# A change to a kernel

A Trainium2 kernel in Tile. Each change is traced through the code before it is run; then its result is given, and at the end why.

## The inputs

From the reference program:

~~~python
D_MODEL = 1024
BATCH = 1
SEQ = 2048
DEPTH = 1
CHUNK = 64
Q_BLOCK = 128
N_MIXERS = 2
EPS = 1e-6
NEG_INF = -1e30
N_MEM = 256
MEM_HEADS = 4
MEM_HEAD_DIM = 64
MEM_WIDTH = MEM_HEADS * MEM_HEAD_DIM
POOL_WINDOWS = (2, 4, 8, 16)
POOL_GROUPS = len(POOL_WINDOWS)
POOL_GROUP_DIM = 192
POOL_WIDTH = POOL_GROUPS * POOL_GROUP_DIM
MLA_HEADS = 6
QK_NOPE = 128
QK_ROPE = 64
V_HEAD = 128
Q_LORA = 384
KV_LORA = 256
MLA_WIDTH = MLA_HEADS * V_HEAD
ROPE_THETA = 10000.0
MIX_WIDTH = POOL_WIDTH + MEM_WIDTH
POOL_IN = POOL_WIDTH + MEM_WIDTH + MIX_WIDTH
MLA_IN = Q_LORA + KV_LORA + QK_ROPE + MEM_WIDTH + MIX_WIDTH
N_POOL_LAYERS = (DEPTH + N_MIXERS - 1) // N_MIXERS
N_MLA_LAYERS = DEPTH // N_MIXERS
kernel_name = "hybrid_pool_mla_memory_trunk"
_drawn_inputs = setup_inputs
def setup_inputs(seed: int = 0) -> dict:
    key = jax.random.key(seed)
    ks = jax.random.split(key, 20)
    f32 = jnp.float32
    def nrm(k, shape, fan_in):
        return jax.random.normal(k, shape, f32) * (fan_in ** -0.5)
    def gain(k, shape):
        return 1.0 + 0.02 * jax.random.normal(k, shape, f32)
    x = jax.random.normal(ks[0], (BATCH, SEQ, D_MODEL), f32)
    mem = jax.random.normal(ks[1], (BATCH, N_MEM, D_MODEL), f32)
    start = jax.random.randint(ks[2], (BATCH, 1), 0, 4096, dtype=jnp.int32)
    positions = (start + jnp.arange(SEQ, dtype=jnp.int32)[None, :]).astype(jnp.int32)
    return {
        "x": x,
        "mem": mem,
        "positions": positions,
        "norm_g": gain(ks[3], (DEPTH, D_MODEL)),
        "mem_norm_g": gain(ks[4], (D_MODEL,)),
        "w_mem_kv": nrm(ks[5], (DEPTH, D_MODEL, 2 * MEM_WIDTH), D_MODEL),
        "w_out": nrm(ks[6], (DEPTH, MIX_WIDTH, D_MODEL), MIX_WIDTH),
        "pool_w_in": nrm(ks[7], (N_POOL_LAYERS, D_MODEL, POOL_IN), D_MODEL),
        "pool_w_group": nrm(ks[8], (N_POOL_LAYERS, POOL_GROUPS, POOL_GROUP_DIM, POOL_GROUP_DIM), POOL_GROUP_DIM),
        "pool_scale": gain(ks[9], (N_POOL_LAYERS, POOL_WIDTH)),
        "mla_w_in": nrm(ks[10], (N_MLA_LAYERS, D_MODEL, MLA_IN), D_MODEL),
        "mla_q_norm_g": gain(ks[11], (N_MLA_LAYERS, Q_LORA)),
        "mla_w_uq": nrm(ks[12], (N_MLA_LAYERS, Q_LORA, MLA_HEADS * (QK_NOPE + QK_ROPE)), Q_LORA),
        "mla_kv_norm_g": gain(ks[13], (N_MLA_LAYERS, KV_LORA)),
        "mla_w_ukv": nrm(ks[14], (N_MLA_LAYERS, KV_LORA, MLA_HEADS * (QK_NOPE + V_HEAD)), KV_LORA),
        "final_norm_g": gain(ks[15], (D_MODEL,)),
    }
def setup_inputs(seed=0):
    import zlib
    import numpy as np
    out = dict(_drawn_inputs(seed))
    spreads = {}
    factors = {'norm_g': 5.063, 'mem_norm_g': 27.433, 'pool_scale': 21.235, 'final_norm_g': 8.17}
    for name, (base, spread) in spreads.items():
        noise = np.random.default_rng([zlib.crc32(name.encode()), seed]).standard_normal(out[name].shape)
        drawn = base * np.exp(spread * noise) if base else spread * noise
        out[name] = __import__('jax').numpy.asarray(drawn.astype(out[name].dtype))
    for name, factor in factors.items():
        out[name] = (out[name] * factor).astype(out[name].dtype)
    return out
~~~

## The kernel

This version passes the check below.

~~~python
from contextlib import ExitStack
import concourse.bass as bass
import concourse.tile as tile
from concourse import mybir
from concourse.masks import make_identity
from concourse._compat import with_exitstack
F32 = mybir.dt.float32
F32R = mybir.dt.float32r
BF16 = mybir.dt.bfloat16
AF = mybir.ActivationFunctionType
ALU = mybir.AluOpType
AX = mybir.AxisListType
P = 128
D = 1024
S = 2048
KT = D // P
BT = 512
NB = S // BT
QT = BT // P
NMEM = 256
GD = 192
NJ = 6
WINDOWS = (2, 4, 8, 16)
HALO = 16
EPS = 1e-6
def _split(nc, hi, lo, src, hi_eng):
    if hi_eng == "pool":
        nc.gpsimd.tensor_scalar(hi, src, 1.0, 1.0, ALU.mult, ALU.mult)
    elif hi_eng == "act":
        nc.scalar.copy(hi, src)
    else:
        nc.vector.tensor_copy(hi, src)
    nc.vector.tensor_tensor(out=lo, in0=src, in1=hi.bitcast(F32), op=ALU.subtract)
def _mm3(nc, ps, ahi, alo, bhi, blo, start, stop):
    nc.tensor.matmul(ps, lhsT=ahi, rhs=bhi, start=start, stop=False)
    nc.tensor.matmul(ps, lhsT=ahi, rhs=blo, start=False, stop=False)
    nc.tensor.matmul(ps, lhsT=alo, rhs=bhi, start=False, stop=stop)
@with_exitstack
def trunk(ctx, tc, x, xT, mem, memT, norm_g, mem_norm_g, w_mem, w_out, w_in, w_uT, w_g, p_scale, final_g,
          cinv, out):
    nc = tc.nc
    pool = lambda name, bufs, **kw: ctx.enter_context(tc.tile_pool(name=name, bufs=bufs, **kw))
    const = pool("const", 1)
    raw = pool("raw", 4)
    whl = pool("whl", 3)
    big = pool("big", 1)
    hp = pool("hp", 8)
    zp = pool("zp", 2)
    sgp = pool("sgp", 2)
    att = pool("att", 2)
    small = pool("small", 4)
    ps_mm = pool("ps_mm", 4, space=bass.MemoryType.PSUM)
    ps_s = pool("ps_s", 2, space=bass.MemoryType.PSUM)
    ps_t = pool("ps_t", 2, space=bass.MemoryType.PSUM)
    dram = pool("dram", 1, space=bass.MemoryType.DRAM)
    wga = hp.tile([P, D], F32, name="h")[:, :4 * GD].rearrange("p (l a e) -> p l a e", l=2, a=2)
    wgb = hp.tile([P, D], F32, name="h")[:, :2 * GD].rearrange("p (a e) -> p a e", a=2)
    psc = hp.tile([P, D], F32, name="h")[:, :4 * GD]
    wus = [big.tile([P, KT, BT], F32, name=n).rearrange("p k t -> p (k t)") for n in ("bh", "bl")]
    wus = [wus[k // 5][:, (k % 5) * 6 * P:(k % 5 + 1) * 6 * P].rearrange("p (g d) -> p g d", g=6) for k in range(KT)]
    for l in range(2):
        nc.sync.dma_start(out=wga[:, l], in_=w_g[l::2, 0:128, :].rearrange("g c e -> c g e"))
        if l == 0:
            nc.sync.dma_start(out=wus[0], in_=w_uT[0])
        nc.sync.dma_start(out=wgb[64 * l:64 * l + 64], in_=w_g[l::2, 128:192, :].rearrange("g c e -> c g e"))
    nc.sync.dma_start(out=psc, in_=p_scale.rearrange("(o f) -> o f", o=1).broadcast_to([P, 4 * GD]))
    for k in range(1, KT):
        nc.sync.dma_start(out=wus[k], in_=w_uT[k])
    w_z = dram.tile([NJ, P, KT, P], F32, name="w_z")
    for k in range(KT):
        zs = whl.tile([P, 4 * GD], F32, name="wlo")
        for l in range(2):
            ps = ps_mm.tile([P, 2, GD], F32, name="mm")
            r = slice(64 * l, 64 * l + 64)
            for a in range(2):
                nc.tensor.matmul(ps[:, a, :], lhsT=wus[k][:, 2 * a + l, :], rhs=wga[:, l, a, :], start=True, stop=False)
                nc.tensor.matmul(ps[:, a, :], lhsT=wus[k][r, 4 + a, :], rhs=wgb[r, a, :], start=False, stop=True)
            by_pair = lambda t: t.rearrange("p (a l e) -> p l a e", a=2, l=2)[:, l]
            nc.vector.tensor_tensor(out=by_pair(zs), in0=ps, in1=by_pair(psc), op=ALU.mult)
        nc.scalar.dma_start(out=w_z[:, :, k, :].rearrange("j p f -> p j f"), in_=zs.rearrange("p (j f) -> p j f", f=P))
    ident = const.tile([P, P], F32, name="ident")
    make_identity(nc, ident)
    gx = const.tile([P, KT], F32, name="gx")
    nc.scalar.dma_start(out=gx, in_=norm_g)
    half = const.tile([P, QT], F32, name="half")
    nc.vector.memset(half, -0.5)
    halo = const.tile([P, NJ, HALO], F32, name="halo")
    nc.vector.memset(halo, 0.0)
    def rstd_of(ssq, n):
        v = small.tile([P, QT], F32, name="var")
        nc.vector.tensor_scalar(v[:, :n], ssq, 1.0 / D, EPS, ALU.mult, ALU.add)
        r = small.tile([P, QT], F32, name="rstd")
        nc.gpsimd.tensor_tensor(out=r[:, :n], in0=v[:, :n], in1=half[:, :n], op=ALU.pow)
        return r
    def sum_sq(src, acc):
        n = src.shape[-1]
        junk = (small.tile([P, BT], BF16, name="junk", bufs=1) if n == BT else
                zp.tile([P, D], BF16, name="rbc", bufs=1))
        nc.scalar.activation(out=junk, in_=src, func=AF.Square, accum_out=acc)
    def bcast_cols(r, n, dst):
        ps = ps_t.tile([P, BT], F32, name="pt")
        for t in range(n):
            rb = small.tile([P, P], F32, name="rb", bufs=2)
            nc.vector.tensor_copy(rb, r[:, t:t + 1].broadcast_to([P, P]))
            nc.tensor.matmul(ps[:, t * P:(t + 1) * P], lhsT=rb, rhs=ident, start=True, stop=True)
        nc.vector.tensor_copy(dst, ps[:, :n * P])
    khi = const.tile([P, 2, 2, NMEM], F32R, name="khi")
    klo = const.tile([P, 2, 2, NMEM], F32R, name="klo")
    vhi = const.tile([P, 2, 2, GD], F32R, name="vhi")
    vlo = const.tile([P, 2, 2, GD], F32R, name="vlo")
    def memory():
        gm = const.tile([P, KT], F32, name="gm")
        nc.scalar.dma_start(out=gm, in_=mem_norm_g)
        ssm = small.tile([P, 2], F32, name="ssm", bufs=1)
        for t in range(2):
            mt = raw.tile([P, D], F32, name="raw")
            nc.sync.dma_start(out=mt, in_=mem[t * P:(t + 1) * P, :])
            sum_sq(mt, ssm[:, t:t + 1])
        rm = rstd_of(ssm, 2)
        rmb = att.tile([P, NMEM], F32, name="pr", bufs=3)
        bcast_cols(rm, 2, rmb)
        nc.vector.tensor_scalar_mul(rmb, rmb, 0.125)
        mts = []
        for c in range(2):
            mt = raw.tile([P, 4, NMEM], F32, name="raw")
            nc.sync.dma_start(out=mt, in_=memT[c])
            nc.vector.tensor_tensor(out=mt, in0=mt, in1=gm[:, 4 * c:4 * c + 4].unsqueeze(2).broadcast_to([P, 4, NMEM]),
                                    op=ALU.mult)
            mts.append(mt)
        pk = [ps_mm.tile([P, NMEM], F32, name="mm") for _ in range(4)]
        for c in range(4):
            wm = raw.tile([P, 2, BT], F32, name="raw")
            nc.sync.dma_start(out=wm, in_=w_mem[c])
            for kk in range(2):
                k = 2 * c + kk
                mk = mts[k // 4][:, k % 4, :]
                for p in range(2):
                    nc.tensor.matmul(pk[p], lhsT=wm[:, kk, p * P:(p + 1) * P], rhs=mk, start=k == 0, stop=k == KT - 1)
                for t in range(2):
                    nc.tensor.matmul(pk[2 + t], lhsT=mk[:, t * P:(t + 1) * P], rhs=wm[:, kk, NMEM:], start=k == 0,
                                     stop=k == KT - 1)
        for p in range(2):
            kf = att.tile([P, NMEM], F32, name="pr", bufs=3)
            nc.vector.tensor_tensor(out=kf, in0=pk[p], in1=rmb, op=ALU.mult)
            for h in range(2):
                r, o = slice(64 * h, 64 * h + 64), slice(64 - 64 * h, 128 - 64 * h)
                _split(nc, khi[r, p, h, :], klo[r, p, h, :], kf[r], "act")
                nc.scalar.dma_start(out=khi[o, p, h, :].bitcast(F32), in_=khi[r, p, h, :].bitcast(F32))
                nc.scalar.dma_start(out=klo[o, p, h, :].bitcast(F32), in_=klo[r, p, h, :].bitcast(F32))
        for v in (vhi, vlo):
            nc.vector.memset(v[:, :, :, 64:128].bitcast(F32), 0.0)
        for t in range(2):
            vf = att.tile([P, NMEM], F32, name="pr", bufs=3)
            nc.vector.tensor_scalar_mul(vf, pk[2 + t], rm[:, t:t + 1])
            src = vf.rearrange("p (a h d) -> p a h d", a=2, h=2)
            for h in range(2):
                o = slice(h * P, h * P + 64)
                _split(nc, vhi[:, t, :, o], vlo[:, t, :, o], src[:, :, h, :], "act")
    def load_w(src, shape):
        wr = raw.tile(shape, F32, name="raw")
        nc.sync.dma_start(out=wr, in_=src)
        hi = whl.tile(shape, F32R, name="whi")
        lo = whl.tile(shape, F32R, name="wlo")
        _split(nc, hi, lo, wr, "pool")
        return hi, lo
    def load_rows(b, t, ss):
        h = hp.tile([P, D], F32, name="h")
        nc.sync.dma_start(out=h, in_=x[b * BT + t * P:b * BT + (t + 1) * P, :])
        sum_sq(h, ss[:, t:t + 1])
        return h
    def row_scale(ss):
        rb = zp.tile([P, BT], F32, name="rbc", bufs=1)
        bcast_cols(rstd_of(ss, QT), QT, rb)
        return rb
    def prep_block(b, rb):
        xh = big.tile([P, KT, BT], F32R, name="xh")
        xl = big.tile([P, KT, BT], F32R, name="xl")
        for c in range(4):
            xr = raw.tile([P, 2, BT], F32, name="raw")
            nc.sync.dma_start(out=xr, in_=xT[b, :, 2 * c:2 * c + 2, :])
            for kk in range(2):
                k = 2 * c + kk
                xk = xr[:, kk, :]
                if b == 0 and kk == 1:
                    nc.gpsimd.tensor_scalar(xk, xk, gx[:, k:k + 1], 1.0, ALU.mult, ALU.mult)
                    nc.gpsimd.tensor_tensor(out=xk, in0=xk, in1=rb, op=ALU.mult)
                else:
                    nc.vector.scalar_tensor_tensor(out=xk, in0=xk, scalar=gx[:, k:k + 1], in1=rb, op0=ALU.mult,
                                                   op1=ALU.mult)
                _split(nc, xh[:, k, :], xl[:, k, :], xr[:, kk, :], "act")
        return xh, xl
    def block(b, hs, xh, xl):
        bh = big.tile([P, KT, BT], F32R, name="bh")
        bl = big.tile([P, KT, BT], F32R, name="bl")
        def project(src):
            hi, lo = load_w(src, [P, KT, P])
            ps = ps_mm.tile([P, BT], F32, name="mm")
            for k in range(KT):
                _mm3(nc, ps, hi[:, k, :], lo[:, k, :], xh[:, k, :], xl[:, k, :], k == 0, k == KT - 1)
            return ps
        def to_branch(prod, e, cols=slice(0, BT)):
            _split(nc, bh[:, e, cols], bl[:, e, cols], prod, "act")
        mq = att.tile([P, 2, 2, BT], F32R, name="mq", bufs=1)
        sg = {}
        y = {}
        probs = {}
        pts = {}
        def mem_query(p):
            ps = project(w_in[p])
            qh = att.tile([P, BT], F32R, name="qh", bufs=1)
            ql = att.tile([P, BT], F32R, name="ql", bufs=1)
            _split(nc, qh, ql, ps, "act")
            for h in range(2):
                r, o = slice(64 * h, 64 * h + 64), slice(64 - 64 * h, 128 - 64 * h)
                nc.scalar.dma_start(out=mq[r, p, h, :].bitcast(F32), in_=qh[r].bitcast(F32))
                nc.scalar.dma_start(out=mq[o, p, h, :].bitcast(F32), in_=ql[r].bitcast(F32))
        def gate(j):
            ps = project(w_in[2 + j])
            sg[j] = sgp.tile([P, BT], F32, name="sg" if j < NJ else "sgm")
            nc.scalar.activation(out=sg[j], in_=ps, func=AF.Silu)
        def pooled(j):
            ps = project(w_z[j])
            z = zp.tile([P, HALO + BT], F32, name="z")
            N = HALO + BT
            nc.scalar.copy(z[:, :HALO], halo[:, j, :])
            nc.scalar.copy(z[:, HALO:], ps)
            if b + 1 < NB:
                nc.scalar.copy(halo[:, j, :], z[:, BT:])
            g0, g1 = (P * j) // GD, (P * j + 64) // GD
            prev, off, sums = z, 0, {}
            for g in range(g1 + 1):
                step = 1 << g
                cur = zp.tile([P, N], F32, name="win", bufs=4)
                rows = slice(0, P) if g <= g0 else slice(64, P)
                a = off + step
                nc.gpsimd.tensor_tensor(out=cur[rows, a:], in0=prev[rows, a:], in1=prev[rows, off:N - step],
                                        op=ALU.add)
                prev, off = cur, a
                sums[g] = cur
            y[j] = z, sums
        def pooled_out(j):
            z, sums = y.pop(j)
            g0, g1 = (P * j) // GD, (P * j + 64) // GD
            yt = sums[g1][:, HALO:]
            for g, rr in ([(g0, slice(0, P))] if g0 == g1 else [(g0, slice(0, 64)), (g1, slice(64, P))]):
                if b == 0:
                    e = small.tile([P, HALO], F32, name="edge")
                    nc.vector.tensor_tensor(out=e[rr], in0=sums[g][rr, HALO:2 * HALO], in1=ci[rr, j, :], op=ALU.mult)
                nc.vector.scalar_tensor_tensor(out=yt[rr], in0=sums[g][rr, HALO:], scalar=1.0 / WINDOWS[g],
                                               in1=z[rr, HALO:], op0=ALU.mult, op1=ALU.subtract)
                if b == 0:
                    nc.vector.tensor_tensor(out=yt[rr, :HALO], in0=e[rr], in1=z[rr, HALO:2 * HALO], op=ALU.subtract)
            nc.vector.tensor_tensor(out=yt, in0=yt, in1=sg[j], op=ALU.mult)
            to_branch(yt, j)
        def scores(i):
            p, t = divmod(i, QT)
            ps = ps_s.tile([P, 2, NMEM], F32, name="sc")
            for h in range(2):
                c = slice(t * P, (t + 1) * P)
                nc.tensor.matmul(ps[:, h, :], lhsT=mq[:, p, h, c], rhs=khi[:, p, h, :], start=True, stop=False)
                nc.tensor.matmul(ps[:, h, :], lhsT=mq[:, p, h, c], rhs=klo[:, p, h, :], start=False, stop=True)
            nm = small.tile([P, 2], F32, name="nm")
            nc.vector.tensor_reduce(out=nm, in_=ps, axis=AX.X, op=ALU.max, negate=True)
            pr = att.tile([P, 2, NMEM], F32, name="pr", bufs=3)
            su = small.tile([P, 2], F32, name="su")
            for h in range(2):
                nc.scalar.activation(out=pr[:, h, :], in_=ps[:, h, :], func=AF.Exp, bias=nm[:, h:h + 1],
                                     accum_out=su[:, h:h + 1])
            rc = small.tile([P, 2], F32, name="rc")
            nc.vector.reciprocal(rc, su)
            for h in range(2):
                nc.vector.tensor_scalar_mul(pr[:, h, :], pr[:, h, :], rc[:, h:h + 1])
            probs[i] = pr
        def transposes(i):
            u, v = divmod(i, 2)
            if v == 0:
                pts[u] = (att.tile([P, 4, NMEM], F32R, name="pth", bufs=1), att.tile([P, 4, NMEM], F32R, name="ptl", bufs=1))
            pr = probs.pop(i)
            ps = ps_t.tile([P, 4, P], F32, name="pt")
            for h in range(2):
                for kt in range(2):
                    nc.tensor.transpose(ps[:, 2 * h + kt, :], pr[:, h, kt * P:(kt + 1) * P], ident)
            c = slice(v * P, (v + 1) * P)
            _split(nc, pts[u][0][:, :, c], pts[u][1][:, :, c], ps, "act")
        def mix_values(u):
            p, hf = divmod(u, 2)
            th, tl = pts.pop(u)
            ps = ps_mm.tile([P, NMEM], F32, name="mm")
            for h in range(2):
                for kt in range(2):
                    w = slice(64 * h, 64 * h + P)
                    n = 2 * h + kt
                    _mm3(nc, ps, vhi[:, kt, p, w], vlo[:, kt, p, w], th[:, n, :], tl[:, n, :], n == 0, n == 3)
            c = slice(hf * NMEM, (hf + 1) * NMEM)
            pm = sg[NJ + p][:, c]
            nc.vector.tensor_tensor(out=pm, in0=ps, in1=pm, op=ALU.mult)
            to_branch(pm, NJ + p, c)
        order = [("q", 0), ("q", 1), ("g", 6), ("g", 7)]
        for j in range(NJ - 1, -1, -1):
            order += [("z", j), ("g", j)]
        for s, (kind, j) in enumerate(order):
            if s == 2 and b == 0:
                memory()
            {"q": mem_query, "g": gate, "z": pooled}[kind](j)
            if s >= 6 and kind == "z":
                pooled_out(j + 1)
            if 0 <= s - 4 < 8:
                transposes(s - 4)
            if s >= 6 and s % 2 == 0 and s < 14:
                mix_values((s - 6) // 2)
            if 0 <= s - 2 < 8:
                scores(s - 2)
            if b + 1 < NB and s >= 11:
                if s == 11:
                    ss = small.tile([P, QT], F32, name="ss")
                    nxt = []
                if s < 15:
                    nxt.append(load_rows(b + 1, s - 11, ss))
                else:
                    rb = row_scale(ss)
        pooled_out(0)
        sso = small.tile([P, 2, QT], F32, name="sso", bufs=2)
        for dh in range(2):
            cols = slice(dh * BT, (dh + 1) * BT)
            pss = [ps_mm.tile([P, BT], F32, name="mm") for _ in range(QT)]
            for group in ((3,), (2,), (1, 0)):
                ws = {c: load_w(w_out[c, dh], [P, 2, BT]) for c in group}
                for t in range(QT):
                    tk = slice(t * P, (t + 1) * P)
                    for c in group:
                        for kk in (1, 0):
                            k = 2 * c + kk
                            _mm3(nc, pss[t], bh[:, k, tk], bl[:, k, tk], ws[c][0][:, kk, :], ws[c][1][:, kk, :],
                                 k == 7, k == 0)
            if dh == 0 and b + 1 < NB:
                nxt = nxt, *prep_block(b + 1, rb)
            for t in range(QT):
                nc.vector.tensor_tensor(out=hs[t][:, cols], in0=pss[t], in1=hs[t][:, cols], op=ALU.add)
                sum_sq(hs[t][:, cols], sso[:, dh, t:t + 1])
        for t in range(QT):
            st = small.tile([P, 1], F32, name="st")
            nc.vector.tensor_tensor(out=st, in0=sso[:, 0, t:t + 1], in1=sso[:, 1, t:t + 1], op=ALU.add)
            ro = rstd_of(st, 1)
            nc.vector.scalar_tensor_tensor(out=hs[t], in0=hs[t], scalar=ro[:, 0:1], in1=gf, op0=ALU.mult,
                                           op1=ALU.mult)
            nc.scalar.dma_start(out=out[b * BT + t * P:b * BT + (t + 1) * P, :], in_=hs[t])
        return nxt if b + 1 < NB else None
    ss0 = small.tile([P, QT], F32, name="ss")
    h0 = [load_rows(0, t, ss0) for t in range(QT)]
    prep = h0, *prep_block(0, row_scale(ss0))
    ci = const.tile([P, NJ, HALO], F32, name="ci")
    nc.scalar.dma_start(out=ci, in_=cinv)
    gf = const.tile([P, D], F32, name="gf")
    nc.scalar.dma_start(out=gf, in_=final_g.rearrange("(o d) -> o d", o=1).broadcast_to([P, D]))
    for b in range(NB):
        prep = block(b, *prep)
def kernel(**inputs):
    import numpy as np
    import concourse.bacc as bacc
    from concourse.bass_utils import run_bass_kernel_spmd as run
    a = {k: np.asarray(v) for k, v in inputs.items()}
    c = np.ascontiguousarray
    x = c(a["x"][0])
    w_in = a["pool_w_in"][0]
    pw = NJ * P
    def tiles(w):
        return w.reshape(KT, P, -1, P).transpose(2, 1, 0, 3)
    ut = w_in[:, :pw].T.reshape(4, GD, KT, P)
    ua = ut[:, :P].transpose(2, 1, 0, 3)
    ub = ut[:, P:].reshape(2, 2 * 64, KT, P).transpose(2, 1, 0, 3)
    rows = np.arange(P)[:, None] + P * np.arange(NJ)[None, :]
    win = np.asarray(WINDOWS, np.float32)[rows // GD]
    cnt = np.minimum(np.arange(1, HALO + 1, dtype=np.float32)[None, None, :], win[:, :, None])
    args = {
        "x": x,
        "xT": c(x.reshape(NB, BT, KT, P).transpose(0, 3, 2, 1)),
        "mem": c(a["mem"][0]),
        "memT": c(a["mem"][0].reshape(NMEM, 2, 4, P).transpose(1, 3, 2, 0)),
        "norm_g": c(a["norm_g"][0].reshape(KT, P).T),
        "mem_norm_g": c(a["mem_norm_g"].reshape(KT, P).T),
        "w_mem": c(a["w_mem_kv"][0].reshape(4, 2, P, 2 * NMEM).transpose(0, 2, 1, 3)),
        "w_out": c(a["w_out"][0].reshape(4, 2, P, 2, BT).transpose(0, 3, 2, 1, 4)),
        "w_in": c(tiles(w_in[:, pw:])),
        "w_uT": c(np.concatenate([ua, ub], axis=2)),
        "w_g": c(a["pool_w_group"][0]),
        "p_scale": c(a["pool_scale"][0]),
        "final_g": c(a["final_norm_g"]),
        "cinv": (1.0 / cnt).astype(np.float32),
    }
    nc = bacc.Bacc("TRN2", target_bir_lowering=False, num_devices=1)
    aps = {k: nc.dram_tensor(f"in_{k}", v.shape, mybir.dt.from_np(v.dtype), kind="ExternalInput").ap()
           for k, v in args.items()}
    aps["out"] = nc.dram_tensor("out_y", (S, D), F32, kind="ExternalOutput").ap()
    with tile.TileContext(nc) as tc:
        trunk(tc, **aps)
    r = run(nc, [{f"in_{k}": v for k, v in args.items()}], core_ids=[0])
    return r.results[0]["out_y"].reshape(1, S, D)
~~~

## The check

Each version is built for the chip and then run in the instruction-level simulator with its race detector on. The run must end, and the outputs must be finite and agree with the reference within bounds. A version can fail by a data race, a semaphore race, a deadlock, NaN or inf, wrong values, a read of memory that it has not written, or a refusal by the build. The simulator fills memory that was never written with NaN and refuses most reads of bytes that still belong to an earlier tile. Tile gives a tile its slot at its first write; tiles of one tag take their slots in the order in which the code first writes them, while other ready work may be reordered; a deadlock over slots is found when the kernel is built.

## Change 1, to the kernel above

~~~diff
--- before.py
+++ after.py
@@ -53,9 +53,9 @@
     ps_s = pool("ps_s", 2, space=bass.MemoryType.PSUM)
     ps_t = pool("ps_t", 2, space=bass.MemoryType.PSUM)
     dram = pool("dram", 1, space=bass.MemoryType.DRAM)
-    wga = hp.tile([P, D], F32, name="h")[:, :4 * GD].rearrange("p (l a e) -> p l a e", l=2, a=2)
-    wgb = hp.tile([P, D], F32, name="h")[:, :2 * GD].rearrange("p (a e) -> p a e", a=2)
-    psc = hp.tile([P, D], F32, name="h")[:, :4 * GD]
+    wga = whl.tile([P, D], F32, name="wlo")[:, :4 * GD].rearrange("p (l a e) -> p l a e", l=2, a=2)
+    wgb = whl.tile([P, D], F32, name="wlo")[:, :2 * GD].rearrange("p (a e) -> p a e", a=2)
+    psc = whl.tile([P, D], F32, name="wlo")[:, :4 * GD]
     wus = [big.tile([P, KT, BT], F32, name=n).rearrange("p k t -> p (k t)") for n in ("bh", "bl")]
     wus = [wus[k // 5][:, (k % 5) * 6 * P:(k % 5 + 1) * 6 * P].rearrange("p (g d) -> p g d", g=6) for k in range(KT)]
     for l in range(2):
@@ -68,7 +68,7 @@
         nc.sync.dma_start(out=wus[k], in_=w_uT[k])
     w_z = dram.tile([NJ, P, KT, P], F32, name="w_z")
     for k in range(KT):
-        zs = whl.tile([P, 4 * GD], F32, name="wlo")
+        zs = wus[k].rearrange("p g d -> p (g d)")
         for l in range(2):
             ps = ps_mm.tile([P, 2, GD], F32, name="mm")
             r = slice(64 * l, 64 * l + 64)
@@ -77,7 +77,7 @@
                 nc.tensor.matmul(ps[:, a, :], lhsT=wus[k][r, 4 + a, :], rhs=wgb[r, a, :], start=False, stop=True)
             by_pair = lambda t: t.rearrange("p (a l e) -> p l a e", a=2, l=2)[:, l]
             nc.vector.tensor_tensor(out=by_pair(zs), in0=ps, in1=by_pair(psc), op=ALU.mult)
-        nc.scalar.dma_start(out=w_z[:, :, k, :].rearrange("j p f -> p j f"), in_=zs.rearrange("p (j f) -> p j f", f=P))
+        nc.scalar.dma_start(out=w_z[:, :, k, :].rearrange("j p f -> p j f"), in_=wus[k])
     ident = const.tile([P, P], F32, name="ident")
     make_identity(nc, ident)
     gx = const.tile([P, KT], F32, name="gx")
@@ -98,7 +98,7 @@
                 zp.tile([P, D], BF16, name="rbc", bufs=1))
         nc.scalar.activation(out=junk, in_=src, func=AF.Square, accum_out=acc)
     def bcast_cols(r, n, dst):
-        ps = ps_t.tile([P, BT], F32, name="pt")
+        ps = ps_mm.tile([P, BT], F32, name="mm")
         for t in range(n):
             rb = small.tile([P, P], F32, name="rb", bufs=2)
             nc.vector.tensor_copy(rb, r[:, t:t + 1].broadcast_to([P, P]))
@@ -112,6 +112,28 @@
         gm = const.tile([P, KT], F32, name="gm")
         nc.scalar.dma_start(out=gm, in_=mem_norm_g)
         ssm = small.tile([P, 2], F32, name="ssm", bufs=1)
+        mhl = big.tile([P, 4, 4, NMEM], F32R, name="bh")
+        for c in range(2):
+            mt = raw.tile([P, 4, NMEM], F32, name="raw")
+            nc.sync.dma_start(out=mt, in_=memT[c])
+            mh, ml = mhl[:, c], mhl[:, 2 + c]
+            for kk in range(4):
+                g = gm[:, 4 * c + kk:4 * c + kk + 1]
+                nc.scalar.mul(mh[:, kk, :], mt[:, kk, :], g)
+                nc.vector.scalar_tensor_tensor(out=ml[:, kk, :], in0=mt[:, kk, :], scalar=g,
+                                               in1=mh[:, kk, :].bitcast(F32), op0=ALU.mult, op1=ALU.subtract)
+        pk = [pl.tile([P, NMEM], F32, name=n) for pl, n in ((ps_s, "sc"), (ps_t, "pt")) for _ in range(2)]
+        for c in range(4):
+            hi, lo = load_w(w_mem[c], [P, 2, BT])
+            for kk in range(2):
+                k = 2 * c + kk
+                mh, ml = mhl[:, k // 4, k % 4, :], mhl[:, 2 + k // 4, k % 4, :]
+                for p in range(2):
+                    w = slice(p * P, (p + 1) * P)
+                    _mm3(nc, pk[p], hi[:, kk, w], lo[:, kk, w], mh, ml, k == 0, k == KT - 1)
+                for t in range(2):
+                    w = slice(t * P, (t + 1) * P)
+                    _mm3(nc, pk[2 + t], mh[:, w], ml[:, w], hi[:, kk, NMEM:], lo[:, kk, NMEM:], k == 0, k == KT - 1)
         for t in range(2):
             mt = raw.tile([P, D], F32, name="raw")
             nc.sync.dma_start(out=mt, in_=mem[t * P:(t + 1) * P, :])
@@ -120,25 +142,6 @@
         rmb = att.tile([P, NMEM], F32, name="pr", bufs=3)
         bcast_cols(rm, 2, rmb)
         nc.vector.tensor_scalar_mul(rmb, rmb, 0.125)
-        mts = []
-        for c in range(2):
-            mt = raw.tile([P, 4, NMEM], F32, name="raw")
-            nc.sync.dma_start(out=mt, in_=memT[c])
-            nc.vector.tensor_tensor(out=mt, in0=mt, in1=gm[:, 4 * c:4 * c + 4].unsqueeze(2).broadcast_to([P, 4, NMEM]),
-                                    op=ALU.mult)
-            mts.append(mt)
-        pk = [ps_mm.tile([P, NMEM], F32, name="mm") for _ in range(4)]
-        for c in range(4):
-            wm = raw.tile([P, 2, BT], F32, name="raw")
-            nc.sync.dma_start(out=wm, in_=w_mem[c])
-            for kk in range(2):
-                k = 2 * c + kk
-                mk = mts[k // 4][:, k % 4, :]
-                for p in range(2):
-                    nc.tensor.matmul(pk[p], lhsT=wm[:, kk, p * P:(p + 1) * P], rhs=mk, start=k == 0, stop=k == KT - 1)
-                for t in range(2):
-                    nc.tensor.matmul(pk[2 + t], lhsT=mk[:, t * P:(t + 1) * P], rhs=wm[:, kk, NMEM:], start=k == 0,
-                                     stop=k == KT - 1)
         for p in range(2):
             kf = att.tile([P, NMEM], F32, name="pr", bufs=3)
             nc.vector.tensor_tensor(out=kf, in0=pk[p], in1=rmb, op=ALU.mult)
@@ -176,24 +179,29 @@
         xh = big.tile([P, KT, BT], F32R, name="xh")
         xl = big.tile([P, KT, BT], F32R, name="xl")
         for c in range(4):
-            xr = raw.tile([P, 2, BT], F32, name="raw")
+            xr = (raw if b else hp).tile([P, 2, BT], F32, name="raw" if b else "h")
             nc.sync.dma_start(out=xr, in_=xT[b, :, 2 * c:2 * c + 2, :])
             for kk in range(2):
                 k = 2 * c + kk
-                xk = xr[:, kk, :]
-                if b == 0 and kk == 1:
-                    nc.gpsimd.tensor_scalar(xk, xk, gx[:, k:k + 1], 1.0, ALU.mult, ALU.mult)
-                    nc.gpsimd.tensor_tensor(out=xk, in0=xk, in1=rb, op=ALU.mult)
+                xk, hi, lo, g = xr[:, kk, :], xh[:, k, :], xl[:, k, :], gx[:, k:k + 1]
+                if rb is None:
+                    nc.scalar.mul(hi, xk, g)
+                    nc.vector.scalar_tensor_tensor(out=lo, in0=xk, scalar=g, in1=hi.bitcast(F32), op0=ALU.mult,
+                                                   op1=ALU.subtract)
                 else:
-                    nc.vector.scalar_tensor_tensor(out=xk, in0=xk, scalar=gx[:, k:k + 1], in1=rb, op0=ALU.mult,
-                                                   op1=ALU.mult)
-                _split(nc, xh[:, k, :], xl[:, k, :], xr[:, kk, :], "act")
+                    nc.vector.scalar_tensor_tensor(out=xk, in0=xk, scalar=g, in1=rb, op0=ALU.mult, op1=ALU.mult)
+                    _split(nc, hi, lo, xk, "act")
         return xh, xl
     def block(b, hs, xh, xl):
-        bh = big.tile([P, KT, BT], F32R, name="bh")
-        bl = big.tile([P, KT, BT], F32R, name="bl")
+        first = [load_w(w_in[p], [P, KT, P]) for p in range(2)]
+        if hs is None:
+            ss = small.tile([P, QT], F32, name="ss")
+            hs = [load_rows(b, t, ss) for t in range(QT)]
+            scale = row_scale(ss)
+        else:
+            scale = None
         def project(src):
-            hi, lo = load_w(src, [P, KT, P])
+            hi, lo = first.pop(0) if first else load_w(src, [P, KT, P])
             ps = ps_mm.tile([P, BT], F32, name="mm")
             for k in range(KT):
                 _mm3(nc, ps, hi[:, k, :], lo[:, k, :], xh[:, k, :], xl[:, k, :], k == 0, k == KT - 1)
@@ -209,6 +217,10 @@
             ps = project(w_in[p])
             qh = att.tile([P, BT], F32R, name="qh", bufs=1)
             ql = att.tile([P, BT], F32R, name="ql", bufs=1)
+            if scale is not None:
+                qf = zp.tile([P, HALO + BT], F32, name="win", bufs=4)[:, :BT]
+                nc.vector.tensor_tensor(out=qf, in0=ps, in1=scale, op=ALU.mult)
+                ps = qf
             _split(nc, qh, ql, ps, "act")
             for h in range(2):
                 r, o = slice(64 * h, 64 * h + 64), slice(64 - 64 * h, 128 - 64 * h)
@@ -217,13 +229,19 @@
         def gate(j):
             ps = project(w_in[2 + j])
             sg[j] = sgp.tile([P, BT], F32, name="sg" if j < NJ else "sgm")
+            if scale is not None:
+                nc.vector.tensor_tensor(out=sg[j], in0=ps, in1=scale, op=ALU.mult)
+                ps = sg[j]
             nc.scalar.activation(out=sg[j], in_=ps, func=AF.Silu)
         def pooled(j):
             ps = project(w_z[j])
             z = zp.tile([P, HALO + BT], F32, name="z")
             N = HALO + BT
             nc.scalar.copy(z[:, :HALO], halo[:, j, :])
-            nc.scalar.copy(z[:, HALO:], ps)
+            if scale is not None:
+                nc.vector.tensor_tensor(out=z[:, HALO:], in0=ps, in1=scale, op=ALU.mult)
+            else:
+                nc.scalar.copy(z[:, HALO:], ps)
             if b + 1 < NB:
                 nc.scalar.copy(halo[:, j, :], z[:, BT:])
             g0, g1 = (P * j) // GD, (P * j + 64) // GD
@@ -299,17 +317,22 @@
         for j in range(NJ - 1, -1, -1):
             order += [("z", j), ("g", j)]
         for s, (kind, j) in enumerate(order):
-            if s == 2 and b == 0:
-                memory()
+            d = s
+            if b == 0:
+                d -= 2
+                if s == 4:
+                    memory()
+            if s == 4:
+                bh, bl = (big.tile([P, KT, BT], F32R, name=n) for n in ("bh", "bl"))
             {"q": mem_query, "g": gate, "z": pooled}[kind](j)
             if s >= 6 and kind == "z":
                 pooled_out(j + 1)
-            if 0 <= s - 4 < 8:
-                transposes(s - 4)
-            if s >= 6 and s % 2 == 0 and s < 14:
-                mix_values((s - 6) // 2)
-            if 0 <= s - 2 < 8:
-                scores(s - 2)
+            if 0 <= d - 4 < 8:
+                transposes(d - 4)
+            if d >= 6 and d % 2 == 0 and d < 14:
+                mix_values((d - 6) // 2)
+            if 0 <= d - 2 < 8:
+                scores(d - 2)
             if b + 1 < NB and s >= 11:
                 if s == 11:
                     ss = small.tile([P, QT], F32, name="ss")
@@ -337,17 +360,18 @@
             for t in range(QT):
                 nc.vector.tensor_tensor(out=hs[t][:, cols], in0=pss[t], in1=hs[t][:, cols], op=ALU.add)
                 sum_sq(hs[t][:, cols], sso[:, dh, t:t + 1])
-        for t in range(QT):
-            st = small.tile([P, 1], F32, name="st")
-            nc.vector.tensor_tensor(out=st, in0=sso[:, 0, t:t + 1], in1=sso[:, 1, t:t + 1], op=ALU.add)
-            ro = rstd_of(st, 1)
-            nc.vector.scalar_tensor_tensor(out=hs[t], in0=hs[t], scalar=ro[:, 0:1], in1=gf, op0=ALU.mult,
-                                           op1=ALU.mult)
-            nc.scalar.dma_start(out=out[b * BT + t * P:b * BT + (t + 1) * P, :], in_=hs[t])
+                if dh == 0:
+                    nc.vector.tensor_scalar(sso[:, 0, t:t + 1], sso[:, 0, t:t + 1], 1.0 / D, EPS, ALU.mult, ALU.add)
+                    continue
+                var, ro = (small.tile([P, 1], F32, name=n) for n in ("varo", "rstdo"))
+                nc.vector.tensor_scalar(var, sso[:, 1, t:t + 1], 1.0 / D, sso[:, 0, t:t + 1], ALU.mult, ALU.add)
+                nc.gpsimd.tensor_tensor(out=ro, in0=var, in1=half[:, :1], op=ALU.pow)
+                for c in ((slice(0, BT), slice(BT, D)) if b == NB - 1 and t == QT - 1 else (slice(0, D),)):
+                    nc.vector.scalar_tensor_tensor(out=hs[t][:, c], in0=hs[t][:, c], scalar=ro, in1=gf[:, c],
+                                                   op0=ALU.mult, op1=ALU.mult)
+                    nc.scalar.dma_start(out=out[b * BT + t * P:b * BT + (t + 1) * P, c], in_=hs[t][:, c])
         return nxt if b + 1 < NB else None
-    ss0 = small.tile([P, QT], F32, name="ss")
-    h0 = [load_rows(0, t, ss0) for t in range(QT)]
-    prep = h0, *prep_block(0, row_scale(ss0))
+    prep = None, *prep_block(0, None)
     ci = const.tile([P, NJ, HALO], F32, name="ci")
     nc.scalar.dma_start(out=ci, in_=cinv)
     gf = const.tile([P, D], F32, name="gf")
~~~

### Trace

1. Hunks in order.
- H1: `wga`, `wgb`, `psc` move from `hp` tag "h" (8 slots) to `whl` tag "wlo" (3 slots).
- H2: `zs` becomes a view of `wus[k]` (tags "bh"/"bl", 6×128 = 768 columns) instead of its own "wlo" tile.
- H3: the `w_z` store reads `wus[k]`.
- H4: the `bcast_cols` PSUM tile moves from "pt" to "mm".
- H5/H6: `memory()` builds split `mhl` in tag "bh"; `pk` goes to two "sc" and two "pt" banks; `w_mem` goes through `load_w` and `_mm3`; the old fp32 path is removed.
- H7: `prep_block` for b=0 stages `xr` in tag "h" and skips `rb`; `block` preloads `first`, and loads `hs` and `scale` for b=0; `bh`, `bl` are created later.
- H8/H9: `mem_query`, `gate`, `pooled` multiply PSUM by `scale` for b=0; `qf` uses tag "win".
- H10: for b=0 the attention steps run on `d = s - 2`, `memory()` at s=4; `bh`, `bl` at s=4.
- H11: the final norm is folded into the `dh` loop, tags "varo", "rstdo"; `prep = None, *prep_block(0, None)`.

2. H1, slots of "wlo". `wga`, `wgb`, `psc` are first written by their DMAs and take all 3 slots. H2 removes the other prologue user of the tag. The next "wlo" tile is `lo` in `first`, which needs a release after the k=7 matmuls; those depend only on `wus`, `wga`, `wgb` and "mm" slots. No cycle. The slot size stays 4096 bytes, as `[P, KT, P]` F32R was already 4096.

3. H2, what is written where. `wus[k]` is `"p (g d) -> p g d", g=6`, so group g holds columns 128g to 128g+127. The matmuls read `lhsT=wus[k][:, 2 * a + l, :]` and `lhsT=wus[k][r, 4 + a, :]`.
- l=0 reads groups 0 and 2 (all partitions) and groups 4, 5 on partitions 0-63.
- l=1 reads groups 1 and 3 (all partitions) and groups 4, 5 on partitions 64-127.

The write is `out=by_pair(zs)` with `"p (a l e) -> p l a e", a=2, l=2`, e=192, so the column is 384a + 192l + e.
- l=0 writes columns 0-191 and 384-575 on all 128 partitions.
- l=1 writes columns 192-383 and 576-767.

4. Does the l=0 write land on data that l=1 still needs? The `tensor_tensor` sits inside `for l in range(2)`, so the l=0 write is traced before the l=1 matmuls. Trip k=0, l=1:
- a=0 reads group 1, columns 128-255; columns 128-191 now hold scaled products.
- a=1 reads group 3, columns 384-511; all of them are overwritten.
- a=0 reads group 4, columns 512-639, partitions 64-127; columns 512-575 are overwritten.
- a=1 reads group 5, columns 640-767; untouched.

Tile tracks this as a read after write on the same tile and orders the l=1 matmuls behind the VectorE write. The access is ordered and the bytes are written under the same tile, so neither the race detector nor the unwritten-memory check fires. The l=1 products use `w_u·w_g·pool_scale` where `w_u` was meant. Trips k=4 (tile "bh", offset 3072) and k=7 (tile "bl", offset 1536) follow the same pattern. Pool groups 1 and 3 of `w_z`, columns 192-383 and 576-767, are wrong on every k.

5. Finite or not? True `w_u` entries are about 1024^-0.5 = 0.03. The l=0 product sums 192 terms against `w_g` of scale 192^-0.5, giving 0.03, times `psc` of about 21 gives 0.66. The corrupt l=1 result is about 0.66 × 21 = 14. With normed rows of scale 5 over 1024 terms, `z` is about 14 × 5 × 32 = 2300; times a gate of order 5 to 20, summed through `w_out` and squared, this stays far below the fp32 range. The final norm rescales it. The output is finite and wrong.

6. H2/H3, legality. VectorE writes F32 SBUF with one PSUM input, as before. The store pairs `p j f` of shape [128, 6, 128] with `wus[k]` of shape [128, 6, 128], both F32, on HWDGE with no cast. The builder has no shape or dtype ground to refuse.

7. H5, tag "bh" (1 slot). Order of first writes: `wus` tile, `mhl` at s=4, then `bh`. `mhl` is 4×4×256×4 = 16384 bytes, the slot size. The `wus` tile is released after the `w_z` stores for k=0-4. `mhl` is last read by the `pk` matmuls in `memory()`. `bh` is first written in `to_branch` from `pooled_out(5)` at s=6. Each release depends only on earlier work. All 16 slices of `mhl` are written (c=0,1; kk=0-3; hi and lo) before the matmuls read `k // 4` and `2 + k // 4`.

8. H5, PSUM. `pk[0..1]` hold both "sc" slots and `pk[2..3]` both "pt" slots. `bcast_cols` inside `memory()` would have needed "pt" while `pk[2..3]` wait on `rm`; H4 moves it to "mm", which is free. The first `scores` for b=0 is at d=2, s=4, after `kf` frees "sc" and after `khi` is written. `transposes(0)` is at s=6. Each `pk` has its own bank and one `start`. "pr" (3 slots): `rmb`, `kf0`, `kf1`, then `vf0` takes the first slot freed, that of `rmb` after the `kf1` multiply or that of `kf0` after its split.

9. Tag "rbc" (1 slot). For b=0: four `junk` tiles from `load_rows`, then `scale`, which lives until `gate(0)` at s=15. Is a `junk` of width D written meanwhile? In `memory()` at s=4: `sum_sq(mt, ssm[:, t:t + 1])` with `mt` of shape [P, D]; n = 1024 ≠ BT, so `junk = zp.tile([P, D], BF16, name="rbc", bufs=1)`. It needs the slot that `scale` holds.

10. Following the wait. `scale` is released after its last read, `tensor_tensor(out=sg[0], in0=ps, in1=scale)` at s=15. Does that read depend on the `junk` write? `junk` gives `ssm`, then `rm`, `rmb`, `kf`, `vf`, the scores and `mix_values`. Tag "sgm" has its own two slots, so `sg[6]`, `sg[7]` block nothing. The path through "bh": `mhl` is released by the `pk` matmuls, which do not need `rm`; so `bh` gets its slot, `pooled_out(5..1)` proceed and free "sg", "z", "win". `gate` and `pooled` need "mm", "whi", "wlo", "raw". "raw" (4 slots): the two `mt` tiles stay held until their `sum_sq`, leaving 2 slots that still cycle. `load_rows(1, ·)` uses "h": slots 4 `hs` plus 4 freed `xr`. "mm": the `bcast_cols` tile in `memory()` is first written only after `rm`, and tiles of one tag are first written in code order; `pooled(5)` at s=4 allocates its "mm" tile after it. So: `junk` waits for `scale`; `scale` waits for `pooled(5)` through `gate(0)`; their "mm" tiles wait behind the `bcast_cols` tile; that waits for `rm`, `ssm`, `junk`. The cycle closes. In the passing code `rb` died in `prep_block(0)`, before `memory()`. The `sum_sq` calls at s=11-14 meet the same held slot.

11. Remaining hunks. H10: d reaches 13 at s=15, covering `transposes(7)` at d=11 and `mix_values(3)` at d=12. H11: `var = sso1/D + (sso0/D + EPS)`, the same variance. "whi"/"wlo": `first` holds 2 of 3 slots and is consumed at s=0, 1.

12. Weighing. Two faults are certain: the slot cycle on "rbc" and "mm" (steps 9-10) and the overwritten weights (steps 3-5). The slot cycle is found when the kernel is built, before any value is computed, so the forecast is a deadlock; wrong values would follow only if it were absent.

Verdict before the run: it deadlocks (chance of passing: 2 in 100).

### Result

The version deadlocked.

~~~text
DeadlockException: Deadlock detected!
Tile z_922 (needed by I-923, InstTensorCopy from kernel.py::240) is waiting for a slot of tag 'z' (without tag= or offset=, a tile's tag is its name) of pool 'zp' (bufs=2); all of that tag's slots are held by z_685, z_792.
Tile h_2460 (needed by I-2461, InstDMACopy from kernel.py::171) is waiting for a slot of tag 'h' (without tag= or offset=, a tile's tag is its name) of pool 'hp' (bufs=8); all of that tag's slots are held by h_1182, h_1257, h_1302, h_1370, h_274, h_278, h_282, h_286.
Tile rbc_598 (needed by I-599, InstActivation from kernel.py::99) is waiting for a slot of tag 'rbc' (without tag= or offset=, a tile's tag is its name) of pool 'zp' (bufs=1); all of that tag's slots are held by rbc_290.
Tile whi_837 (needed by I-839, InstTensorScalarPtr from kernel.py::28) is waiting for a slot of tag 'whi' (without tag= or offset=, a tile's tag is its name) of pool 'whl' (bufs=3); all of that tag's slots are held by whi_656, whi_714, whi_763.
Tile raw_983 (needed by I-984, InstDMACopy from kernel.py::164) is waiting for a slot of tag 'raw' (without tag= or offset=, a tile's tag is its name) of pool 'raw' (bufs=4); all of that tag's slots are held by raw_596, raw_600, raw_835, raw_891.
If the tiles on a line above must be live at the same time, raise bufs= for their tag or give some of them another tag.
  line 418, in kernel: with tile.TileContext(nc) as tc:
~~~

## Trying a fix

Steps 9 and 10 found it: rbc_598, the `junk` of kernel.py::99, waits for the one 'rbc' slot, held by rbc_290, which is `scale`; raw_596 and raw_600 are the two stuck `mt`. The patch also mends the overwritten weights of steps 3 to 5.

~~~diff
--- before.py
+++ after.py
@@ -70,11 +70,13 @@
     for k in range(KT):
         zs = wus[k].rearrange("p g d -> p (g d)")
+        pair = [ps_mm.tile([P, 2, GD], F32, name="mm") for _ in range(2)]
         for l in range(2):
-            ps = ps_mm.tile([P, 2, GD], F32, name="mm")
+            ps = pair[l]
             r = slice(64 * l, 64 * l + 64)
             for a in range(2):
                 nc.tensor.matmul(ps[:, a, :], lhsT=wus[k][:, 2 * a + l, :], rhs=wga[:, l, a, :], start=True, stop=False)
                 nc.tensor.matmul(ps[:, a, :], lhsT=wus[k][r, 4 + a, :], rhs=wgb[r, a, :], start=False, stop=True)
-            by_pair = lambda t: t.rearrange("p (a l e) -> p l a e", a=2, l=2)[:, l]
+        by_pair = lambda t: t.rearrange("p (a l e) -> p l a e", a=2, l=2)[:, l]
+        for l, ps in enumerate(pair):
             nc.vector.tensor_tensor(out=by_pair(zs), in0=ps, in1=by_pair(psc), op=ALU.mult)
         nc.scalar.dma_start(out=w_z[:, :, k, :].rearrange("j p f -> p j f"), in_=wus[k])
@@ -96,5 +98,5 @@
         n = src.shape[-1]
         junk = (small.tile([P, BT], BF16, name="junk", bufs=1) if n == BT else
-                zp.tile([P, D], BF16, name="rbc", bufs=1))
+                att.tile([P, D], BF16, name="qh", bufs=1))
         nc.scalar.activation(out=junk, in_=src, func=AF.Square, accum_out=acc)
     def bcast_cols(r, n, dst):
~~~

The wide `junk` takes the "qh" slot, also 2048 bytes, whose `qh` tiles die after their copies into `mq`, independent of `memory()`. `scale` then keeps "rbc" alone until `gate(0)`, before the next `row_scale`. Both "mm" products of one k are now traced before `wus[k]` is overwritten, using two of four banks. SBUF does not grow. The remaining risk is a slot cycle or wrong value that the deadlock hid; success looks likely. Chance of passing: 84 in 100.

The patched version passed the check.

The pass confirms that the build finds no deadlock and the values are within bounds; the patched version was not run on a chip. The patch cures both faults. The kernel before the change let the l=0 scaling of one k overlap its l=1 matmuls; change 1 had already lost that overlap (step 4), and the patch does not bring it back. The patch ties the wide `junk` tiles to the `qh` tiles through one slot. The same helper line serves the row loads at s=11-14. No run tested either hunk alone.

## Why change 1 failed

The slot rule is the check's: a tile takes its slot at its first write, and tiles of one tag are first written in code order. Before the change, `rb` was last read in `prep_block(0, ...)`, ahead of `memory()`.

Second rule: ordering two accesses does not keep the old value, so every read of the old value must precede an overwrite in place. Before the change `zs` had its own tile.

On a chip. The build stops while the instructions are being ordered, so no program exists and nothing reaches a chip.

The trace in hindsight. The message and the pass bear out the held slot of step 9. The end of step 10 closes the cycle through "mm", a link that the message does not print.

Step 10 is false in three places. "`pooled_out(5..1)` proceed and free "sg", "z", "win"": none proceeds, since `pooled_out(5)` needs `pooled(5)`, and the message shows both "z" slots held by `z_685` and `z_792`. "leaving 2 slots that still cycle": all 4 "raw" slots end up held, the last two by `raw_835` and `raw_891`. "so `bh` gets its slot": `bh` takes its slot at its first write, in `to_branch` from `pooled_out(5)`, which is not reached.

The overwrite of steps 3-4 recounts correctly; no run showed its effect on the values, and the finite size in step 5 is an estimate. The patched version keeps the tags examined in steps 2, 7 and 8, which settles those slot questions for the build.

To carry over. When a change lengthens the life of a tile, list every tile of its tag written during the new lifetime, scratch outputs inside helpers included. Where the tag's other slots cannot serve them (with `bufs=1` there are none), test whether the holder's last read waits on any of them, also through the first-write order of another tag.
